# A change to a kernel

A Trainium2 kernel in raw Bass. Each change is traced through the code before it is run; then its result is given, and at the end why.

## The inputs

From the reference program:

~~~python
D_MODEL = 1024
BATCH = 1
SEQ = 256
DEPTH = 2
DEC_BATCH = 1
DEC_SEQ = 64
PAST_LEN = 512
CHUNK = 64
N_HEADS = 8
HEAD_DIM = 64
D_ATTN = N_HEADS * HEAD_DIM
IDX_HEADS = 8
IDX_DIM = 64
TOPK_MAX = 256
D_CONF = 512
CONF_WIDTH = 31
D_SC = 512
SC_WIDTH = 3
N_BRANCH = 3
D_BRANCH = 512
D_FF = 2816
N_EXPERTS = 8
TOP_K_EXPERTS = 2
D_FF_EXPERT = 1408
N_DENSE = (DEPTH + 1) // 2
N_MOE = DEPTH // 2
EPS = 1e-6
SPLIT_SIZES = (D_ATTN, HEAD_DIM, HEAD_DIM, IDX_HEADS * IDX_DIM, IDX_DIM, IDX_HEADS,
               2 * D_CONF, 3 * D_SC, N_BRANCH * D_MODEL)
D_IN = D_ATTN + 2 * HEAD_DIM + IDX_HEADS * IDX_DIM + IDX_DIM + IDX_HEADS + 2 * D_CONF + 3 * D_SC + N_BRANCH * D_MODEL
kernel_name = "streaming_hybrid_dsa_conformer_shortconv"
~~~

The reference program's inputs, by name, type and shape:

~~~text
x_prompt: float32 [1, 256, 1024]
x_sample: float32 [1, 64, 1024]
cache_k: float32 [2, 1, 512, 64]
cache_v: float32 [2, 1, 512, 64]
cache_idx_k: float32 [2, 1, 512, 64]
state_conv_conformer: float32 [2, 1, 30, 512]
state_conv_short: float32 [2, 1, 2, 512]
c_prompt: float32 [1, 1024]
c_sample: float32 [1, 1024]
w_ada: float32 [2, 1024, 6144]
b_ada: float32 [2, 6144]
g_norm_mix: float32 [2, 1024]
g_norm_ffn: float32 [2, 1024]
w_in: float32 [2, 1024, 6856]
w_dw_conf: float32 [2, 31, 512]
b_dw_conf: float32 [2, 512]
ln_conf_g: float32 [2, 512]
ln_conf_b: float32 [2, 512]
w_dw_short: float32 [2, 3, 512]
w_branch: float32 [2, 3, 512, 1024]
w_out: float32 [2, 1024, 1024]
w_ffn_in: float32 [1, 1024, 5632]
w_ffn_out: float32 [1, 2816, 1024]
w_router: float32 [1, 1024, 8]
b_router: float32 [1, 8]
w_exp_in: float32 [1, 8, 1024, 2816]
w_exp_out: float32 [1, 8, 1408, 1024]
g_final: float32 [1024]
~~~

## The kernel

This version passes the check below. Parts that the changes do not touch are left out, as marked.

~~~python
from contextlib import ExitStack
import numpy as np
import concourse.bass as bass
from concourse import mybir
F32 = mybir.dt.float32
U32 = mybir.dt.uint32
I32 = mybir.dt.int32
ALU = mybir.AluOpType
ACT = mybir.ActivationFunctionType
AX = mybir.AxisListType.X
P = 128
D = 1024
DC = D // P
TP, TS = 256, 64
T = TP + TS
TW = T + TS
DEPTH = 2
# ... lines 18 to 20 left out
NH, HD = 8, 64
# ... lines 22 to 27 left out
DFF, DFE, NE = 2816, 1408, 8
FC, EC = DFF // P, DFE // P
# ... lines 30 to 41 left out
TAKEN = float(np.float32(-3e38))
# ... lines 43 to 45 left out
UC_P, UC_S = CH, 2 * CH + TP
US_P, US_S = SH, 2 * SH + TP
R_BADA, R_GMIX, R_GFFN, R_BDW, R_LNG, R_LNB, R_WSH, R_GFIN, R_C = 0, 48, 56, 64, 68, 72, 76, 88, 96
# ... lines 49 to 54 stand in the diff
    stages = [("ada", 0, 24, 0), ("ada", 1, 24, 0)]
    for l in range(DEPTH):
        stages += [("qkv", l, 7, 0), ("glu", l, 4, 1), ("cxs", l, 4, 1), ("bgate", l, 2, 0), ("gates", l, 12, 0),
                   ("short", l, 4, 1), ("attn", l, 4, 1), ("conf", l, 4, 1), ("out", l, 4, 1)]
# ... lines 59 to 65 stand in the diff
        t += count * uses_tmp
    return first, tmp
def build(nc, x_prompt, x_sample, cache_k, cache_v, cache_idx_k, state_conv_conformer, state_conv_short,
# ... lines 69 to 72 left out
    first, tmp_before = plan()
    ADA_CHUNKS = 2 * 24
    with ExitStack() as ctx:
        def sb(name, shape, dt=F32):
            return ctx.enter_context(nc.sbuf_tensor(name, shape, dt))
        def sem(name):
            return ctx.enter_context(nc.semaphore(name))
        xT = sb("xT", [P, DC, T])
        hT = sb("hT", [P, DC, T])
        tok = sb("tok", [P, 3 * D])
# ... lines 83 to 103 left out
        tmp = sb("tmp", [P, 2, 2, T])
# ... lines 105 to 108 left out
        vec = sb("vec", [P, DEPTH, NROWS])
        dwc = sb("dwc", [P, DEPTH, CW * BC])
        cT = sb("cT", [P, DC, 2])
        mods = sb("mods", [P, DEPTH, 48, 2])
        gain = sb("gain", [P, DEPTH, 2, DC, 2])
        hist = sb("hist", [P, DEPTH, BC, CH + SH])
        ident = sb("ident", [P, P])
        ones = sb("ones", [P, P])
        top8 = sb("top8", [P, 8])
        iws = sb("iws", [P, 3, NH])
        nmax = sb("nmax", [P, 2])
        psums = sb("psums", [P, 2])
# ... lines 121 to 128 stand in the diff
        comb = sb("comb", [P, 3, NE])
        comb2 = sb("comb2", [P, NE])
        rsc = sb("rsc", [P, 8])
# ... lines 132 to 142 stand in the diff
        confT = qT
        shortT = u_short[:, :, :].rearrange("p a b -> p (a b)")[:, 0:BC * T].rearrange("p (a b) -> p a b", a=BC)
        rel = merged[:, :, :].rearrange("p a b -> p (a b)")[:, 0:1920].rearrange("p (a b) -> p a b", a=2)
        sq = merged
        acc = merged
        mmp = ctx.enter_context(nc.psum_tensor("mmp", [P, 4, 512], F32))
        lg = ctx.enter_context(nc.psum_tensor("lg", [P, 1024], F32))
        px = ctx.enter_context(nc.psum_tensor("px", [P, 512], F32))
        py = ctx.enter_context(nc.psum_tensor("py", [P, 512], F32))
        consts_ready = sem("consts_ready")
        w_full = [sem(f"w_full{i}") for i in range(SLOTS)]
        chunk_done = sem("chunk_done")
        pair_evac = sem("pair_evac")
        tmp_ready = sem("tmp_ready")
        tmp_free = sem("tmp_free")
# ... lines 158 to 161 left out
        pro_tr = sem("pro_tr")
        pro_copied = sem("pro_copied")
        c_ready = sem("c_ready")
        mods_ready = sem("mods_ready")
# ... lines 166 to 201 left out
        hid_ready = sem("hid_ready")
        rt_done = sem("rt_done")
# ... lines 204 to 211 stand in the diff
        y_stored = sem("y_stored")
        dve_step = sem("dve_step")
        pool_step = sem("pool_step")
        w3 = {"in": w_in.rearrange("l (c p) n -> l p c n", p=P),
              "ada": w_ada.rearrange("l (c p) n -> l p c n", p=P),
# ... lines 217 to 222 left out
        def slot_view(slot, k, n):
            return ring[:, slot, 0:k * n].rearrange("p (k n) -> p k n", k=k)
# ... lines 225 to 228 left out
        def _(sp):
            def load(n, parts, it=None, per=SLOTS):
                if it is not None:
                    sp.wait_ge(chunk_done, it * per + (n - SLOTS + 1))
                elif n >= SLOTS:
                    sp.wait_ge(chunk_done, n - SLOTS + 1)
                assert len(parts) == 2
                for dst, src in parts:
                    sp.dma_start(dst, src).then_inc(w_full[n % SLOTS], 16)
            def halves(v, src, k):
                return [(v[:, 0:k // 2], src[:, 0:k // 2]), (v[:, k // 2:k], src[:, k // 2:k])]
            def cols(n, src, c0, k=DC, width=2 * P):
                return halves(slot_view(n % SLOTS, k, width), src[:, :, c0:c0 + width], k)
            def two_blocks(n, src, ca, cb, k=DC):
                v = slot_view(n % SLOTS, k, 2 * P)
                return [(v[:, :, 0:P], src[:, :, ca:ca + P]), (v[:, :, P:2 * P], src[:, :, cb:cb + P])]
# ... lines 245 to 258 left out
            for l in range(DEPTH):
# ... lines 260 to 290 left out
                if l % 2 == 0:
                    n0 = first["ffn_in", l]
                    with sp.Fori(0, FC // SLOTS) as it:
                        for k in range(SLOTS):
                            load(n0 + k, dyn_two(n0 + k, w3["ffn_in"][l // 2], it * (SLOTS * P) + P * k, DFF), it)
                    for k in range(FC - FC % SLOTS, FC):
                        load(n0 + k, two_blocks(n0 + k, w3["ffn_in"][l // 2], P * k, DFF + P * k))
                    n0 = first["ffn_out", l]
                    with sp.Fori(0, DC // SLOTS) as it:
                        for k in range(SLOTS):
# ... lines 301 to 321 stand in the diff
            for l in range(DEPTH):
                pool.wait_ge(pro_copied, 14)
# ... lines 324 to 329 left out
                for stage, buf, op, os in (("glu", u_conf, UC_P, UC_S), ("cxs", u_short, US_P, US_S)):
                    for j in range(BC):
                        t = tmp_before[stage, l] + j
                        pool.wait_ge(tmp_ready, t + 1)
# ... lines 334 to 337 left out
                        nc.gpsimd.sem_inc(tmp_free, 1)
        @block.tensor
        def _(pe):
            def group(out, pairs, **kw):
                for i, (a, b) in enumerate(pairs):
                    ins = nc.tensor.matmul(out, a, b, start=(i == 0), stop=(i == len(pairs) - 1), **kw)
                return ins
            def w_wait(n, it=None):
                if it is None:
                    pe.wait_ge(w_full[n % SLOTS], 32 * (n // SLOTS + 1))
                else:
                    pe.wait_ge(w_full[n % SLOTS], it * 32 + 32 * (n // SLOTS + 1))
# ... lines 350 to 355 left out
            def pair_chunk(n, rhs, k=DC, blocks=((0, P), (P, P)), it=None, each=None, width=2 * P):
# ... lines 357 to 365 left out
                ins.then_inc(chunk_done, 1)
            def norm_sums(k):
                pe.wait_ge(sq_ready, k + 1)
                group(py[:, 0:T], [(ones[:], sq[:, c, :]) for c in range(DC)]).then_inc(sum_ready, 1)
            def h_rhs(i):
                return hT[:, i, :]
            def h_each(k):
                return lambda i: pe.wait_ge(h_ready, DC * k + i + 1)
            batch = [0]
            def pro(trs):
                b = batch[0]
                batch[0] += 1
                if b >= 4:
                    pe.wait_ge(pro_copied, b - 3)
# ... lines 380 to 386 stand in the diff
                               (b[:, P:P + CW * BC], vrows[0:CW * BC, l, 1, :], CW * BC)])
            pe.wait_ge(x_loaded, 32)
            for t in range(3):
                m = P if t < 2 else TS
                for g in range(2):
                    pro(lambda b: [(b[:, j * P:j * P + m], x_tok[0:m, t, (4 * g + j) * P:(4 * g + j + 1) * P], m)
                                   for j in range(4)])
            pe.wait_ge(caches_loaded, 16 * 14)
            for l in range(DEPTH):
                for m in range(2):
                    pro(lambda b: [(b[:, j * P:(j + 1) * P], craw[:, l, m, j, :], P) for j in range(4)])
# ... lines 398 to 415 stand in the diff
                pair_chunk(n, h_rhs, blocks=((0, P),), width=P, each=h_each(2 * l))
                pair_chunk(n + 1, h_rhs, blocks=((0, P),), width=P)
# ... lines 418 to 421 left out
                pe.wait_ge(pair_evac, n + 3 - ADA_CHUNKS + 1)
                for t in range(3):
                    bank = (lg[:, 0:512], lg[:, 512:1024], px)[t]
# ... lines 425 to 449 left out
                for s, (buf, c0, w) in enumerate(((u_conf, UC_P + TP - CH, CH), (u_conf, UC_S + TS - CH, CH),
                                                  (u_short, US_P + TP - SH, SH), (u_short, US_S + TS - SH, SH))):
                    bank = (lg[:, 0:512], lg[:, 512:1024], px, py)[s]
# ... lines 453 to 536 left out
                if l % 2 == 0:
# ... lines 538 to 543 left out
                    n0 = first["ffn_in", l]
# ... lines 545 to 549 left out
                    pe.wait_ge(hid_ready, FC)
# ... lines 551 to 553 left out
                else:
                    for c in range(DC):
                        pe.wait_ge(h_ready, DC * (2 * l + 1) + c + 1)
                    pe.wait_ge(router_loaded, 32)
                    for t in range(3):
                        m = P if t < 2 else TS
                        ts = slice(t * P, t * P + m)
# ... lines 561 to 593 stand in the diff
                t, g = b // 2, b % 2
                m = P if t < 2 else TS
                if b >= 4:
                    pe.wait_ge(y_copied, b - 3)
                for j in range(4):
                    ins = nc.tensor.transpose(mmp[0:m, b % 4, j * P:(j + 1) * P], hT[:, 4 * g + j, t * P:t * P + m],
                                              ident[:])
                ins.then_inc(y_tr, 1)
        @block.scalar
        def _(act):
            copy = nc.scalar.copy
# ... lines 605 to 615 left out
            act.dma_start(x_tok[:, 0:2, :], x_prompt[0].rearrange("(t p) d -> p t d", p=P)).then_inc(x_loaded, 16)
            act.dma_start(x_tok[0:TS, 2, :], x_sample[0]).then_inc(x_loaded, 16)
            for l in range(DEPTH):
                for m, cache in enumerate((cache_k, cache_idx_k)):
                    src = cache[l, 0].rearrange("(k p) d -> p k d", p=P)
                    for r in range(2):
                        act.dma_start(craw[:, l, m, :, r * HD:(r + 1) * HD], src).then_inc(caches_loaded, 16)
# ... lines 623 to 625 left out
            act.dma_start(wr[:], w_router[0].rearrange("(c p) e -> p c e", p=P)).then_inc(router_loaded, 16)
            act.dma_start(br[:], b_router[0:1, :]).then_inc(router_loaded, 16)
            act.wait_ge(pro_copied, 1)
# ... lines 629 to 634 stand in the diff
                act.wait_ge(ms_ready, k + 1)
                nc.scalar.activation(std[:], var[:], ACT.Sqrt).then_inc(std_ready, 1)
                for c in range(DC):
                    act.wait_ge(xn_ready, DC * k + c + 1)
                    for s, ts in enumerate((slice(0, TP), slice(TP, T))):
                        b = shift_of(c, s)
                        ins = nc.scalar.activation(hT[:, c, ts], hT[:, c, ts], ACT.Identity, scale=gain_of(c, s),
                                                   bias=0.0 if b is None else b)
                    ins.then_inc(h_ready, 1)
            def chunk_wait(n, it=None, per=SLOTS):
                act.wait_ge(chunk_done, n + 1 if it is None else it * per + (n + 1))
            def pair(n, b, m=P):
                return mmp[0:m, 2 * (n % 2) + b, 0:T]
            def to_tmp(n, t, f0, f1, it=None):
                chunk_wait(n, it)
                if it is not None:
                    act.wait_ge(tmp_free, it * SLOTS + (t - 1))
                elif t >= 2:
                    act.wait_ge(tmp_free, t - 1)
                ins = nc.scalar.activation(tmp[:, t % 2, 0, :], pair(n, 0), f0)
                if f1 is not None:
                    ins = nc.scalar.activation(tmp[:, t % 2, 1, :], pair(n, 1), f1)
                ins.then_inc(tmp_ready, 1)
                act.wait_ge(tmp_ready, (t + 1) if it is None else it * SLOTS + (t + 1))
                act.sem_inc(pair_evac, 1)
            for l in range(DEPTH):
                def gain_of(which):
                    return lambda c, s: gain[:, l, which, c, s:s + 1]
# ... lines 663 to 669 stand in the diff
                copy(kT[:, 0:T], pair(n, 0))
                copy(kT[:, T:TW], pair(n, 0)[:, TP:T])
                copy(kTs[:, l, PAST:NKS], pair(n, 0)[:, TP:T]).then_inc(pair_evac, 1)
                n += 1
                chunk_wait(n)
                copy(ikT[:, 0:T], pair(n, 0))
                copy(ikT[:, T:TW], pair(n, 0)[:, TP:T])
                copy(ikTs[:, l, PAST:NKS], pair(n, 0)[:, TP:T]).then_inc(pair_evac, 1)
                for j in range(2):
# ... lines 679 to 682 left out
                    ins.then_inc(pair_evac, 1)
# ... lines 684 to 688 left out
                for t in range(3):
                    act.wait_ge(kv_tr, 3 * l + t + 1)
                    bank = (lg[:, 0:512], lg[:, 512:1024], px)[t]
# ... lines 692 to 785 left out
                for c in range(BC):
                    ins = nc.scalar.activation(confT[:, c, :], hT[:, c, :], ACT.Silu,
                                               scale=vec[:, l, R_LNG + c:R_LNG + c + 1],
                                               bias=vec[:, l, R_LNB + c:R_LNB + c + 1])
# ... lines 790 to 794 left out
                if l % 2 == 0:
                    n0, t0 = first["ffn_in", l], tmp_before["ffn_in", l]
# ... lines 797 to 799 left out
                    for k in range(FC - FC % SLOTS, FC):
                        to_tmp(n0 + k, t0 + k, ACT.Silu, ACT.Copy)
                    n0, t0 = first["ffn_out", l], tmp_before["ffn_out", l]
                    with act.Fori(0, DC // SLOTS) as it:
                        for k in range(SLOTS):
                            to_tmp(n0 + k, t0 + k, ACT.Copy, None, it)
                else:
# ... lines 807 to 827 stand in the diff
                if t < 2:
                    act.dma_start(y_prompt[0, t * P:(t + 1) * P, :], x_tok[:, t, :]).then_inc(y_stored, 16)
                else:
                    act.dma_start(y_sample[0], x_tok[0:TS, t, :]).then_inc(y_stored, 16)
            act.wait_ge(y_stored, 48)
            act.wait_ge(stored, 16 * 10 * DEPTH)
        @block.vector
        def _(dve):
            V = nc.vector
            steps = [0]
            def link(ins):
                steps[0] += 1
                ins.then_inc(dve_step, 1)
                dve.wait_ge(dve_step, steps[0])
            b = 0
            def pro(dst, src):
                nonlocal b
                dve.wait_ge(pro_tr, b + 1)
                if not isinstance(dst, list):
                    dst, src = [dst], [src]
                for i, (d, s) in enumerate(zip(dst, src)):
                    ins = V.tensor_copy(d, s(mmp[:, b % 4, :]))
                ins.then_inc(pro_copied, 1)
                b += 1
            for l in range(DEPTH):
                dve.wait_ge(pro_tr, b + 1)
                link(V.tensor_copy(vec[:, l, :], mmp[:, b % 4, 0:NROWS]))
                V.tensor_copy(dwc[:, l, :], mmp[:, b % 4, P:P + CW * BC]).then_inc(pro_copied, 1)
                b += 1
            for t in range(3):
                m = P if t < 2 else TS
# ... lines 859 to 861 left out
            for l in range(DEPTH):
                for dst in (kTs, ikTs):
# ... lines 864 to 879 stand in the diff
                V.tensor_scalar(var[:], py[:, 0:T], 1.0 / D, EPS, ALU.mult, ALU.add).then_inc(ms_ready, 1)
                dve.wait_ge(std_ready, k + 1)
                link(V.reciprocal(rstd[:], std[:]))
                for c in range(DC):
                    V.tensor_tensor(hT[:, c, :], xT[:, c, :], rstd[:], ALU.mult).then_inc(xn_ready, 1)
# ... lines 885 to 887 left out
            for l in range(DEPTH):
# ... lines 889 to 904 left out
                for a, z, k in score_areas:
                    for r in range(k // 8):
                        src = score if r == 0 else work
# ... lines 908 to 1017 left out
                if l % 2 == 0:
                    t0 = tmp_before["ffn_in", l]
                    def gate_up(t, f, wait_to):
                        dve.wait_ge(tmp_ready, wait_to)
                        V.tensor_tensor(f, tmp[:, t % 2, 0, :], tmp[:, t % 2, 1, :], ALU.mult).then_inc(hid_ready, 1)
                    with dve.Fori(0, FC // SLOTS) as it:
                        for k in range(SLOTS):
                            f = hid[:, bass.ds(it * SLOTS + k, 1), :].rearrange("p a t -> p (a t)")
                            gate_up(t0 + k, f, it * SLOTS + (t0 + k + 1))
                            dve.wait_ge(hid_ready, it * SLOTS + (k + 1))
                            dve.sem_inc(tmp_free, 1)
                    for k in range(FC - FC % SLOTS, FC):
                        gate_up(t0 + k, hid[:, k, :], t0 + k + 1)
                        dve.wait_ge(hid_ready, k + 1)
                        dve.sem_inc(tmp_free, 1)
                    t0 = tmp_before["ffn_out", l]
                    for k in range(DC):
                        dve.wait_ge(tmp_ready, t0 + k + 1)
                        add_to_x(k, tmp[:, (t0 + k) % 2, 0, :], 1).then_inc(tmp_free, 1)
# ... lines 1037 to 1045 stand in the diff
                        link(V.max(out=top8[0:m, :], in_=rl[0:m, t, :]))
                        link(V.max_index(out=idx_u[0:m, :], in_max=top8[0:m, :], in_values=rl[0:m, t, :]))
# ... lines 1048 to 1085 stand in the diff
                dve.sem_inc(x_ready, 1)
            norm(4)
            for b in range(6):
                t, g = b // 2, b % 2
                m = P if t < 2 else TS
                dve.wait_ge(y_tr, b + 1)
                V.tensor_copy(x_tok[0:m, t, g * 512:(g + 1) * 512], mmp[0:m, b % 4, :]).then_inc(y_copied, 1)
# ... lines 1093 to 1115 left out
~~~

## The check

Each version is built for the chip and then run in the instruction-level simulator with its race detector on. The run must end, and the outputs must be finite and agree with the reference within bounds. A version can fail by a data race, a semaphore race, a deadlock, NaN or inf, wrong values, a read of memory that it has not written, or a refusal by the build. The simulator fills memory that was never written with NaN and refuses most reads of bytes that still belong to an earlier tile.

## Change 1, to the kernel above

~~~diff
--- before.py
+++ after.py
@@ -49,6 +49,9 @@
 NROWS = 112
 SLOTS = 4
 SLOT = 2 * EC * P
+NP = (2 * T - NE) // P + NE
+CPP = 18
+GW = (512, 512, DFE - 1024)
 NUNITS = 12
 def plan():
     first, tmp, n, t = {}, {}, 0, 0
@@ -59,7 +62,7 @@
         if l % 2 == 0:
             stages += [("ffn_in", l, FC, 1), ("ffn_out", l, DC, 1)]
         else:
-            stages += [("moe", l, 16, 1)]
+            stages += [("moe", l, CPP, 0)]
     for name, l, count, uses_tmp in stages:
         first[name, l], tmp[name, l] = n, t
         n += count
@@ -121,8 +124,11 @@
         prec = sb("prec", [P, 2])
         wr = sb("wr", [P, DC, NE])
         br = sb("br", [1, NE])
-        iota_i = sb("iota_i", [P, NE], I32)
-        iota_f = sb("iota_f", [P, NE])
+        iota_i = sb("iota_i", [P, P], I32)
+        iota_f = sb("iota_f", [P, P])
+        upper = sb("upper", [P, P])
+        pass_i = sb("pass_i", [P, NP + 2], I32)
+        wslot = sb("wslot", [P, 1])
         idx_u = sb("idx_u", [P, 8], U32)
         idx_f = sb("idx_f", [P, 8])
         rl = sb("rl", [P, 3, NE])
@@ -132,11 +138,30 @@
         x_tok = tok[:, :].rearrange("p (t d) -> p t d", t=3)
         st_out = tok[:, 0:4 * DB].rearrange("p (s d) -> p s d", s=4)
         kvtok = tok[:, 4 * DB:4 * DB + 3 * 328].rearrange("p (t d) -> p t d", t=3)
-        comb_bc = tok[:, 0:NE * T].rearrange("p (e t) -> p e t", e=NE)
+        h_tok = x_tok
         wide_flat = wide[:, :, :].rearrange("p a b -> p (a b)")
         vrows = wide_flat[:, 0:DEPTH * 256].rearrange("p (l m c) -> p l m c", l=DEPTH, m=2)
+        modrow = wide_flat[:, 4608:4608 + DEPTH * 1536].rearrange("p (l n) -> p l n", l=DEPTH)
         craw = wide_flat[:, 512:512 + DEPTH * 1024].rearrange("p (l m k c) -> p l m k c", l=DEPTH, m=2, k=4)
         hraw = wide_flat[:, 2560:2560 + DEPTH * 1024].rearrange("p (l m c) -> p l m c", l=DEPTH, m=2)
+        xg = wide_flat[:, 0:1024].rearrange("p (c s) -> p c s", c=DC)
+        hid_tok = wide_flat[:, 1024:1024 + DFE]
+        hidT = wide_flat[:, 2432:2432 + DFE].rearrange("p (f s) -> p f s", f=EC)
+        y = wide_flat[:, 3840:4864]
+        S = wide_flat[:, 4864:5248].rearrange("p (t s) -> p t s", t=3)
+        ST = wide_flat[:, 5248:5248 + T]
+        NPT = NP + 1
+        small = wide_flat[:, 5600:7680]
+        def table(at, *dims):
+            n = int(np.prod(dims))
+            v = small[:, at:at + n]
+            return v if len(dims) == 1 else v.rearrange("p (a b) -> p a b", a=dims[0])
+        member, rank = table(0, 3, NE), table(24, 3, NE)
+        count, npass, cum = table(48, NE), table(56, NE), table(64, NE)
+        ended, picked = table(80, NPT, NE), table(192, NPT, NE)
+        pass_e, pass_start, pass_base = table(304, NPT), table(320, NPT), table(336, NPT)
+        prod = small[:, 360:360 + 3 * NPT * NE].rearrange("p (t a e) -> p t a e", t=3, a=NPT)
+        row_rank, row_in, row_w = table(700, 3, NPT), table(740, 3, NPT), table(780, 3, NPT)
         gates = wide
         hid = wide
         attnT = iqT[:, :, 0:T]
@@ -204,8 +229,24 @@
         rt_d = sem("rt_d")
         rt_e = sem("rt_e")
         comb_ready = sem("comb_ready")
-        cb_done = sem("cb_done")
-        cb_copied = sem("cb_copied")
+        ada_evac = sem("ada_evac")
+        mod_tr = sem("mod_tr")
+        ht_tr = sem("ht_tr")
+        ht_copied = sem("ht_copied")
+        rank_done = sem("rank_done")
+        tables_ready = sem("tables_ready")
+        s_ready = sem("s_ready")
+        xg_done = sem("xg_done")
+        xg_ready = sem("xg_ready")
+        silu_ready = sem("silu_ready")
+        hg_ready = sem("hg_ready")
+        hid_tr = sem("hid_tr")
+        hidT_ready = sem("hidT_ready")
+        st2_tr = sem("st2_tr")
+        st2_ready = sem("st2_ready")
+        yslot_ready = sem("yslot_ready")
+        sc2_done = sem("sc2_done")
+        sc2_added = sem("sc2_added")
         y_ready = sem("y_ready")
         y_tr = sem("y_tr")
         y_copied = sem("y_copied")
@@ -301,21 +342,37 @@
                             load(n0 + k, dyn_cols(n0 + k, w3["ffn_out"][l // 2], it * (SLOTS * P) + P * k, FC, P), it)
                 else:
                     n0 = first["moe", l]
-                    with sp.Fori(0, NE) as e:
+                    sp.wait_ge(tables_ready, 1)
+                    total = sp.value_load(pass_i[0:1, NP + 1:NP + 2], min_val=5, max_val=NP)
+                    with sp.Fori(0, total) as p:
+                        e = sp.value_load(pass_i[0:1, bass.ds(p, 1)], min_val=0, max_val=NE - 1)
                         win_e = w3["exp_in"][l // 2, bass.ds(e, 1)].rearrange("e p c n -> (e p) c n")
                         wout_e = w3["exp_out"][l // 2, bass.ds(e, 1)].rearrange("e p c n -> (e p) c n")
-                        for k in range(EC):
-                            load(n0 + k, two_blocks(n0 + k, win_e, P * k, DFE + P * k), e, 16)
-                        for k in range(4):
-                            n = n0 + EC + k
-                            load(n, cols(n, wout_e, 2 * P * k, EC), e, 16)
+                        k = 0
+                        for g, w in enumerate(GW):
+                            for c0 in (512 * g, DFE + 512 * g):
+                                for r in range(0, DC, 4):
+                                    v = slot_view((n0 + k) % SLOTS, 4, w)
+                                    load(n0 + k, halves(v, win_e[:, r:r + 4, c0:c0 + w], 4), p, 20)
+                                    k += 1
+                        for f in range(0, EC, 2):
+                            m = min(2, EC - f)
+                            v = slot_view((n0 + k) % SLOTS, m, D)
+                            src = wout_e[:, f:f + m, :]
+                            load(n0 + k, [(v[:, :, h * 512:(h + 1) * 512], src[:, :, h * 512:(h + 1) * 512])
+                                          for h in range(2)], p, 20)
+                            k += 1
         @block.gpsimd
         def _(pool):
             nc.gpsimd.memset(ident[:], 0.0).then_inc(pool_step, 1)
             nc.gpsimd.memset(ones[:], 1.0).then_inc(consts_ready, 1)
             nc.gpsimd.memset(u_conf[:, :, 0:CH], 0.0).then_inc(consts_ready, 1)
-            nc.gpsimd.iota(iota_i[:], pattern=[[1, NE]], base=0, channel_multiplier=0).then_inc(pool_step, 1)
-            pool.wait_ge(pool_step, 2)
+            nc.gpsimd.memset(modrow, 0.0).then_inc(consts_ready, 1)
+            nc.gpsimd.memset(upper[:], 1.0).then_inc(pool_step, 1)
+            nc.gpsimd.iota(iota_i[:], pattern=[[1, P]], base=0, channel_multiplier=0).then_inc(pool_step, 1)
+            pool.wait_ge(pool_step, 3)
+            nc.gpsimd.affine_select(out=upper[:], in_=upper[:], compare_op=ALU.is_gt, fill=0.0, base=0,
+                                    pattern=[[1, P]], channel_multiplier=-1).then_inc(consts_ready, 1)
             nc.gpsimd.tensor_copy(iota_f[:], iota_i[:]).then_inc(consts_ready, 1)
             nc.gpsimd.affine_select(out=ident[:], in_=ident[:], compare_op=ALU.not_equal, fill=1.0, base=0,
                                     pattern=[[-1, P]], channel_multiplier=1).then_inc(consts_ready, 1)
@@ -380,7 +437,7 @@
                 for out, in_, k in trs(mmp[:, b % 4, :]):
                     ins = nc.tensor.transpose(out, in_, ident[0:k, 0:k])
                 ins.then_inc(pro_tr, 1)
-            pe.wait_ge(consts_ready, 4)
+            pe.wait_ge(consts_ready, 6)
             pe.wait_ge(rows_loaded, 16 * 26)
             for l in range(DEPTH):
                 pro(lambda b: [(b[:, 0:NROWS], vrows[0:NROWS, l, 0, :], NROWS),
@@ -398,18 +455,28 @@
                 pro(lambda b: [(b[:, j * 32:j * 32 + CH], hraw[0:CH, l, 0, j * P:(j + 1) * P], CH) for j in range(4)]
                     + [(b[:, j * 32 + CH:j * 32 + 32], hraw[0:SH, l, 1, j * P:(j + 1) * P], SH) for j in range(4)])
             pe.wait_ge(c_ready, 1)
-            def ada_chunk(n, out, it):
-                w_wait(n, it)
-                v = slot_view(n % SLOTS, DC, 2 * P)
-                for b in range(2):
-                    ins = group(out(b), [(v[:, i, b * P:(b + 1) * P], cT[:, i, :]) for i in range(DC)])
-                ins.then_inc(chunk_done, 1)
-            for l in range(DEPTH):
-                acc_bank = (px, py)[l]
+            for l in range(DEPTH):
                 n0 = first["ada", l]
                 with pe.Fori(0, 24 // SLOTS) as it:
                     for k in range(SLOTS):
-                        ada_chunk(n0 + k, lambda b: acc_bank[:, bass.ds(it * (4 * SLOTS) + (4 * k + 2 * b), 2)], it)
+                        n = n0 + k
+                        w_wait(n, it)
+                        if l == 0:
+                            pe.wait_ge(ada_evac, it * SLOTS + 1) if k == 0 else None
+                        else:
+                            pe.wait_ge(ada_evac, it * SLOTS + (n - SLOTS + 2))
+                        v = slot_view(n % SLOTS, DC, 2 * P)
+                        ins = group(mmp[32 * k:32 * k + 2, k, 0:2 * P], [(cT[:, i, :], v[:, i, :]) for i in range(DC)])
+                        ins.then_inc(chunk_done, 1)
+                pe.wait_ge(ada_evac, n0 + 25)
+                for b in range(3):
+                    bank = (lg[:, 0:512], lg[:, 512:1024], px)[b]
+                    if l:
+                        pe.wait_ge(mods_ready, 1)
+                    for q in range(4):
+                        ins = nc.tensor.transpose(bank[:, q * P:(q + 1) * P],
+                                                  modrow[:, l, (4 * b + q) * P:(4 * b + q + 1) * P], ident[:])
+                    ins.then_inc(mod_tr, 1)
             for l in range(DEPTH):
                 norm_sums(2 * l)
                 n = first["qkv", l]
@@ -561,33 +628,101 @@
                         ins = group(px[0:m, t * NE:(t + 1) * NE],
                                     [(hT[:, c, ts], wr[:, c, :]) for c in range(DC)] + [(ones[0:1, 0:m], br[0:1, :])])
                     ins.then_inc(rt_done, 1)
+                    for b in range(6):
+                        t, g = b // 2, b % 2
+                        m = P if t < 2 else TS
+                        if b >= 4:
+                            pe.wait_ge(ht_copied, b - 3)
+                        for j in range(4):
+                            ins = nc.tensor.transpose(mmp[0:m, b % 4, j * P:(j + 1) * P],
+                                                      hT[:, 4 * g + j, t * P:t * P + m], ident[:])
+                        ins.then_inc(ht_tr, 1)
                     pe.wait_ge(comb_ready, 1)
-                    for e in range(NE):
-                        if e >= 2:
-                            pe.wait_ge(cb_copied, e - 1)
-                        o = (e % 2) * 512
-                        for t in range(3):
-                            m = P if t < 2 else TS
-                            ins = nc.tensor.matmul(lg[:, o + t * P:o + t * P + m],
-                                                   comb[0:m, t, e:e + 1].broadcast_to([m, P]), ident[0:m, 0:m],
-                                                   start=True, stop=True)
-                        ins.then_inc(cb_done, 1)
+                    rows = (P, P, TS)
+                    for t in range(3):
+                        m = rows[t]
+                        group(py[0:m, t * NE:(t + 1) * NE], [(upper[0:m, 0:m], member[0:m, t, :])]
+                              + [(ones[:, 0:m], member[:, b, :]) for b in range(t)])
+                    group(py[:, 3 * NE:4 * NE], [(ones[0:rows[t], :], member[0:rows[t], t, :])
+                                                 for t in range(3)]).then_inc(rank_done, 1)
+                    pe.wait_ge(tables_ready, 1)
+                    total = pe.value_load(pass_i[0:1, NP + 1:NP + 2], min_val=5, max_val=NP)
+                    def gather():
+                        for c in range(DC):
+                            ins = group(lg[:, c * P:(c + 1) * P],
+                                        [(h_tok[0:rows[t], t, c * P:(c + 1) * P], S[0:rows[t], t, :])
+                                         for t in range(3)])
+                        ins.then_inc(xg_done, 1)
+                    scatter_banks = (lg[:, 0:T], lg[:, 512:512 + T], px[:, 0:T], py[:, 0:T])
+                    def scatter(done):
+                        for c in range(DC):
+                            if c >= 4:
+                                pe.wait_ge(sc2_added, done + (c - 3))
+                            nc.tensor.matmul(scatter_banks[c % 4], y[:, c * P:(c + 1) * P], ST, start=True,
+                                             stop=True).then_inc(sc2_done, 1)
+                    def hid_transposes(b):
+                        bank = (px, py, px)[b]
+                        for f in range(4 * b, min(4 * b + 4, EC)):
+                            ins = nc.tensor.transpose(bank[:, (f % 4) * P:(f % 4 + 1) * P],
+                                                      hid_tok[:, f * P:(f + 1) * P], ident[:])
+                        ins.then_inc(hid_tr, 1)
+                    pe.wait_ge(ht_copied, 6)
+                    pe.wait_ge(s_ready, 1)
+                    gather()
                     n0 = first["moe", l]
-                    with pe.Fori(0, NE) as e:
-                        for k in range(15):
+                    with pe.Fori(0, total) as p:
+                        def weights(k):
+                            fills = 5 if k % 4 < 2 else 4
                             n = n0 + k
-                            fills = 4 if n % SLOTS != (n0 + 15) % SLOTS else 3
-                            pe.wait_ge(w_full[n % SLOTS], e * (32 * fills) + 32 * (n // SLOTS + 1))
-                            pe.wait_ge(pair_evac, e * 15 + (n - ADA_CHUNKS - (k > 0)))
-                            kk, src = (DC, hT) if k < EC else (EC, hid)
-                            v = slot_view(n % SLOTS, kk, 2 * P)
-                            for b in range(2):
-                                for i in range(kk):
-                                    if k == EC and b == 0:
-                                        pe.wait_ge(hid_ready, e * EC + (FC + i + 1))
-                                    ins = nc.tensor.matmul(mmp[:, 2 * (k % 2) + b, 0:T], v[:, i, b * P:(b + 1) * P],
-                                                           src[:, i, :], start=(i == 0), stop=(i == kk - 1))
-                            ins.then_inc(chunk_done, 1 if k < 14 else 2)
+                            pe.wait_ge(w_full[n % SLOTS], p * (32 * fills) + 32 * (n // SLOTS + 1))
+                            return (n0 + k) % SLOTS
+                        pe.wait_ge(xg_ready, p + 1)
+                        k = 0
+                        for g, w in enumerate(GW):
+                            for role in range(2):
+                                bank = mmp[:, 2 * (g % 2) + role, 0:w]
+                                if role == 0:
+                                    if g == 1:
+                                        pe.wait_ge(yslot_ready, p + 1)
+                                    else:
+                                        pe.wait_ge(hg_ready, p * 3 + 1) if g == 2 else pe.wait_ge(yslot_ready, p + 1)
+                                for r in range(0, DC, 4):
+                                    v = slot_view(weights(k), 4, w)
+                                    for i in range(4):
+                                        ins = nc.tensor.matmul(bank, xg[:, r + i, :], v[:, i, :],
+                                                               start=(r + i == 0), stop=(r + i == DC - 1))
+                                    ins.then_inc(chunk_done, 1)
+                                    k += 1
+                            if g == 0:
+                                scatter(p * DC)
+                                pe.wait_ge(sc2_added, p * DC + DC)
+                                for t in range(3):
+                                    ins = nc.tensor.transpose(py[:, t * P:t * P + rows[t]], S[0:rows[t], t, :],
+                                                              ident[0:rows[t], 0:rows[t]])
+                                group(px[:, 0:1], [(S[0:rows[t], t, :], row_w[0:rows[t], t, bass.ds(p, 1)])
+                                                   for t in range(3)]).then_inc(st2_tr, 1)
+                        pe.wait_ge(st2_ready, p + 1)
+                        pe.wait_ge(hg_ready, p * 3 + 2)
+                        hid_transposes(0)
+                        hid_transposes(1)
+                        pe.wait_ge(s_ready, p + 2)
+                        gather()
+                        pe.wait_ge(hg_ready, p * 3 + 3)
+                        pe.wait_ge(hidT_ready, p * 3 + 1)
+                        hid_transposes(2)
+                        for f0 in range(0, EC, 2):
+                            v = slot_view(weights(k), min(2, EC - f0), D)
+                            for f in range(f0, min(f0 + 2, EC)):
+                                if f % 4 == 0:
+                                    pe.wait_ge(hidT_ready, p * 3 + (f // 4 + 1))
+                                for h in range(2):
+                                    ins = nc.tensor.matmul(mmp[:, 2 + h, :], hidT[:, f, :],
+                                                           v[:, f - f0, h * 512:(h + 1) * 512],
+                                                           start=(f == 0), stop=(f == EC - 1))
+                            ins.then_inc(chunk_done, 1 if f0 + 2 < EC else 3)
+                            k += 1
+                    pe.wait_ge(yslot_ready, total + 1)
+                    scatter(total * DC)
             norm_sums(4)
             pe.wait_ge(h_ready, DC * 5)
             for b in range(6):
@@ -629,6 +764,15 @@
             for s in range(2):
                 ins = nc.scalar.activation(cT[:, :, s], vec[:, 0, R_C + 8 * s:R_C + 8 * s + 8], ACT.Silu)
             ins.then_inc(c_ready, 1)
+            act.wait_ge(consts_ready, 6)
+            act.sem_inc(ada_evac, 1)
+            for l in range(DEPTH):
+                n0 = first["ada", l]
+                with act.Fori(0, 24 // SLOTS) as it:
+                    for k in range(SLOTS):
+                        act.wait_ge(chunk_done, it * SLOTS + (n0 + k + 1))
+                        rows = slice(32 * k, 32 * k + 2)
+                        copy(modrow[rows, l, bass.ds(it * 256, 256)], mmp[rows, k, 0:256]).then_inc(ada_evac, 1)
             def norm(k, gain_of, shift_of):
                 act.wait_ge(x_ready, k + 1)
                 nc.scalar.activation(sq[:], xT[:], ACT.Square).then_inc(sq_ready, 1)
@@ -663,7 +807,7 @@
                 def shift_of(which):
                     return lambda c, s: mods[:, l, 24 * which + c, s:s + 1]
                 if l == 0:
-                    act.wait_ge(mods_ready, 1)
+                    act.wait_ge(mods_ready, DEPTH)
                 norm(2 * l, gain_of(0), shift_of(0))
                 n = first["qkv", l]
                 chunk_wait(n)
@@ -807,21 +951,44 @@
                     act.wait_ge(rt_d, 1)
                     nc.scalar.activation(rsc[:, 3:6], rsc[:, 0:3], ACT.Exp).then_inc(rt_e, 1)
                     act.wait_ge(stored, 16 * 10 * DEPTH)
-                    for e in range(NE):
-                        act.wait_ge(cb_done, e + 1)
-                        copy(comb_bc[:, e, :], lg[:, (e % 2) * 512:(e % 2) * 512 + T]).then_inc(cb_copied, 1)
-                    n0, t0 = first["moe", l], tmp_before["moe", l]
-                    with act.Fori(0, NE) as e:
-                        for k in range(15):
-                            t = t0 + k
-                            act.wait_ge(chunk_done, e * 16 + (n0 + k + 1))
-                            act.wait_ge(tmp_free, e * 15 + (t - (k > 0)))
-                            nc.scalar.activation(tmp[:, k % 2, 0, :], mmp[:, 2 * (k % 2), 0:T],
-                                                 ACT.Silu if k < EC else ACT.Copy)
-                            nc.scalar.activation(tmp[:, k % 2, 1, :], mmp[:, 2 * (k % 2) + 1, 0:T],
-                                                 ACT.Copy).then_inc(tmp_ready, 1)
-                            act.wait_ge(tmp_ready, e * 15 + (t + 1))
-                            act.sem_inc(pair_evac, 1)
+                    for b in range(6):
+                        t, g = b // 2, b % 2
+                        m = P if t < 2 else TS
+                        act.wait_ge(ht_tr, b + 1)
+                        copy(h_tok[0:m, t, g * 512:(g + 1) * 512], mmp[0:m, b % 4, :]).then_inc(ht_copied, 1)
+                    act.wait_ge(tables_ready, 1)
+                    total = act.value_load(pass_i[0:1, NP + 1:NP + 2], min_val=5, max_val=NP)
+                    def gathered():
+                        copy(xg, lg[:, :].rearrange("p (c s) -> p c s", c=DC)).then_inc(xg_ready, 1)
+                    def hid_copy(b):
+                        w = min(4, EC - 4 * b)
+                        copy(hidT[:, 4 * b:4 * b + w, :],
+                             (px, py, px)[b][:, 0:w * P].rearrange("p (f s) -> p f s", f=w)).then_inc(hidT_ready, 1)
+                    act.wait_ge(xg_done, 1)
+                    gathered()
+                    n0 = first["moe", l]
+                    with act.Fori(0, total) as p:
+                        for g, w in enumerate(GW):
+                            act.wait_ge(chunk_done, p * 20 + (n0 + 4 * g + 2))
+                            nc.scalar.activation(hid_tok[:, 512 * g:512 * g + w], mmp[:, 2 * (g % 2), 0:w],
+                                                 ACT.Silu).then_inc(silu_ready, 1)
+                            if g == 0:
+                                act.wait_ge(st2_tr, p + 1)
+                                copy(ST, py[:, 0:T])
+                                copy(wslot[:], px[:, 0:1]).then_inc(st2_ready, 1)
+                        for b in range(2):
+                            act.wait_ge(hid_tr, p * 3 + (b + 1))
+                            hid_copy(b)
+                        act.wait_ge(xg_done, p + 2)
+                        gathered()
+                        act.wait_ge(hid_tr, p * 3 + 3)
+                        hid_copy(2)
+                        act.wait_ge(chunk_done, p * 20 + (n0 + 20))
+                        act.wait_ge(st2_ready, p + 1)
+                        for h in range(2):
+                            ins = nc.scalar.activation(y[:, h * 512:(h + 1) * 512], mmp[:, 2 + h, :], ACT.Copy,
+                                                       scale=wslot[:, 0:1])
+                        ins.then_inc(yslot_ready, 1)
             norm(4, lambda c, s: vec[:, 0, R_GFIN + c:R_GFIN + c + 1], lambda c, s: None)
             for t in range(3):
                 act.wait_ge(y_copied, 2 * (t + 1))
@@ -864,16 +1031,22 @@
                     pro(dst[:, l, 0:PAST], lambda s: s)
                 pro(hist[:, l, :, :], lambda s: s[:, 0:P].rearrange("p (j t) -> p j t", j=4))
             for l in range(DEPTH):
-                dve.wait_ge(chunk_done, first["ada", l] + 24)
-                bank = (px, py)[l]
-                bias = vec[:, l, R_BADA:R_BADA + 48].unsqueeze(2).broadcast_to([P, 48, 2])
-                link(V.tensor_tensor(mods[:, l, :, :], bank[:, 0:96].rearrange("p (j s) -> p j s", s=2), bias, ALU.add))
+                for b in range(3):
+                    dve.wait_ge(mod_tr, 3 * l + b + 1)
+                    bank = (lg[:, 0:512], lg[:, 512:1024], px)[b].rearrange("p (q g w) -> p q g w", q=4, g=4)
+                    for q in range(4):
+                        i, h = (4 * b + q) // 2, q % 2
+                        j = slice(8 * i + h, 8 * i + h + 7, 2)
+                        ins = V.tensor_tensor(mods[:, l, j, :], bank[:, q, :, 0:2],
+                                              vec[:, l, R_BADA:R_BADA + 48][:, j].unsqueeze(2).broadcast_to([P, 4, 2]),
+                                              ALU.add)
+                link(ins)
                 for w, r in ((0, R_GMIX), (1, R_GFFN)):
                     link(V.tensor_scalar(gain[:, l, w, :, :], mods[:, l, 24 * w + 8:24 * w + 16, :], 1.0, None, ALU.add))
                     link(V.tensor_tensor(gain[:, l, w, :, :], gain[:, l, w, :, :],
                                          vec[:, l, r:r + 8].unsqueeze(2).broadcast_to([P, DC, 2]), ALU.mult))
+                dve.sem_inc(mods_ready, 1)
             dve.wait_ge(pro_copied, 14)
-            dve.sem_inc(mods_ready, 1)
             dve.sem_inc(x_ready, 1)
             def norm(k):
                 dve.wait_ge(sum_ready, k + 1)
@@ -1037,9 +1210,8 @@
                     dve.wait_ge(tmp_free, t0 + DC)
                 else:
                     dve.wait_ge(rt_done, 1)
-                    link(V.memset(comb[:], 0.0))
+                    link(V.memset(small, 0.0))
                     link(V.memset(rsc[:], 0.0))
-                    tops = []
                     for t in range(3):
                         m = P if t < 2 else TS
                         link(V.tensor_copy(rl[0:m, t, :], px[0:m, t * NE:(t + 1) * NE]))
@@ -1048,38 +1220,87 @@
                         link(V.tensor_copy(idx_f[0:m, 2 * t:2 * t + 2], idx_u[0:m, 0:2]))
                         link(V.tensor_tensor(rsc[0:m, t:t + 1], top8[0:m, 1:2], top8[0:m, 0:1], ALU.subtract))
                     dve.sem_inc(rt_d, 1)
+                    iota8 = iota_f[:, 0:NE]
+                    for t in range(3):
+                        m = P if t < 2 else TS
+                        link(V.tensor_scalar(member[0:m, t, :], iota8[0:m, :], idx_f[0:m, 2 * t:2 * t + 1], None,
+                                             ALU.is_equal))
+                        link(V.tensor_scalar(comb2[0:m, :], iota8[0:m, :], idx_f[0:m, 2 * t + 1:2 * t + 2], None,
+                                             ALU.is_equal))
+                        link(V.tensor_tensor(member[0:m, t, :], member[0:m, t, :], comb2[0:m, :], ALU.add))
+                    dve.sem_inc(comb_ready, 1)
                     dve.wait_ge(rt_e, 1)
+                    link(V.memset(comb[:], 0.0))
                     link(V.tensor_scalar(rsc[:, 0:3], rsc[:, 3:6], 1.0, None, ALU.add))
                     link(V.reciprocal(rsc[:, 0:3], rsc[:, 0:3]))
                     link(V.tensor_tensor(rsc[:, 3:6], rsc[:, 3:6], rsc[:, 0:3], ALU.mult))
                     for t in range(3):
                         m = P if t < 2 else TS
-                        link(V.tensor_scalar(comb[0:m, t, :], iota_f[0:m, :], idx_f[0:m, 2 * t:2 * t + 1],
+                        link(V.tensor_scalar(comb[0:m, t, :], iota8[0:m, :], idx_f[0:m, 2 * t:2 * t + 1],
                                              rsc[0:m, t:t + 1], ALU.is_equal, ALU.mult))
-                        link(V.tensor_scalar(comb2[0:m, :], iota_f[0:m, :], idx_f[0:m, 2 * t + 1:2 * t + 2],
+                        link(V.tensor_scalar(comb2[0:m, :], iota8[0:m, :], idx_f[0:m, 2 * t + 1:2 * t + 2],
                                              rsc[0:m, 3 + t:4 + t], ALU.is_equal, ALU.mult))
                         link(V.tensor_tensor(comb[0:m, t, :], comb[0:m, t, :], comb2[0:m, :], ALU.add))
-                    dve.sem_inc(comb_ready, 1)
+                    dve.wait_ge(rank_done, 1)
+                    link(V.tensor_copy(rank, py[:, 0:3 * NE].rearrange("p (t e) -> p t e", t=3)))
+                    link(V.tensor_copy(count, py[:, 3 * NE:4 * NE]))
+                    link(V.tensor_scalar(npass, count, 0.5, None, ALU.is_gt))
+                    for more in range(1, (T + P - 1) // P):
+                        link(V.tensor_scalar(cum, count, P * more + 0.5, None, ALU.is_gt))
+                        link(V.tensor_tensor(npass, npass, cum, ALU.add))
+                    link(V.tensor_tensor_scan(cum, ones[:, 0:NE], npass, 0.0, ALU.mult, ALU.add))
+                    pass_no = iota_f[:, 0:NPT]
+                    def over_e(ap):
+                        return ap.unsqueeze(2).broadcast_to([P, NPT, NE])
+                    def over_p(ap):
+                        return ap.unsqueeze(1).broadcast_to([P, NPT, NE])
+                    link(V.tensor_tensor(ended, over_p(cum), over_e(pass_no), ALU.is_le))
+                    link(V.tensor_reduce(pass_e, ended, AX, ALU.add))
+                    link(V.tensor_tensor(picked, ended, over_p(npass), ALU.mult))
+                    link(V.tensor_reduce(pass_start, picked, AX, ALU.add))
+                    link(V.tensor_tensor(pass_base, pass_no, pass_start, ALU.subtract))
+                    link(V.tensor_scalar(pass_base, pass_base, float(P), -1.0, ALU.mult, ALU.add))
+                    link(V.tensor_copy(pass_i[:, 0:NPT], pass_e))
+                    link(V.tensor_copy(pass_i[:, NPT:NPT + 1], cum[:, NE - 1:NE]))
+                    link(V.tensor_tensor(picked, over_p(iota8), over_e(pass_e), ALU.is_equal))
+                    for dst, src in ((row_rank, rank), (row_in, member), (row_w, comb)):
+                        for t in range(3):
+                            link(V.tensor_tensor(prod[:, t], picked, over_p(src[:, t, :]), ALU.mult))
+                        link(V.tensor_reduce(dst, prod, AX, ALU.add))
+                    base3 = pass_base.unsqueeze(1).broadcast_to([P, 3, NPT])
+                    link(V.tensor_tensor(row_rank, row_rank, base3, ALU.subtract))
+                    link(V.tensor_tensor(row_rank, row_rank, row_in, ALU.mult))
+                    link(V.tensor_scalar(row_rank, row_rank, -1.0, None, ALU.add))
+                    dve.sem_inc(tables_ready, 1)
+                    total = dve.value_load(pass_i[0:1, NP + 1:NP + 2], min_val=5, max_val=NP)
+                    def select_slots(p):
+                        for t in range(3):
+                            r = row_rank[:, t, 0:1] if p is None else row_rank[:, t, bass.ds(p + 1, 1)]
+                            ins = V.tensor_scalar(S[:, t, :], iota_f[:], r, None, ALU.is_equal)
+                        ins.then_inc(s_ready, 1)
+                    select_slots(None)
+                    link(V.memset(ST, 0.0))
                     link(V.memset(acc[:], 0.0))
-                    dve.wait_ge(cb_copied, NE)
-                    t0 = tmp_before["moe", l]
-                    with dve.Fori(0, NE) as e:
-                        for k in range(EC):
-                            dve.wait_ge(tmp_ready, e * 15 + (t0 + k + 1))
-                            V.tensor_tensor(hid[:, k, :], tmp[:, k % 2, 0, :], tmp[:, k % 2, 1, :],
-                                            ALU.mult).then_inc(hid_ready, 1)
-                            dve.wait_ge(hid_ready, e * EC + (FC + k + 1))
-                            dve.sem_inc(tmp_free, 1)
-                        cb = comb_bc[:, bass.ds(e, 1), :].broadcast_to([P, 2, T])
-                        for k in range(4):
-                            dve.wait_ge(tmp_ready, e * 15 + (t0 + EC + k + 1))
-                            both = tmp[:, (EC + k) % 2, :, :]
-                            V.tensor_tensor(both, both, cb, ALU.mult).then_inc(dve_step, 1)
-                            dve.wait_ge(dve_step, e * 4 + (steps[0] + k + 1))
-                            dst = acc[:, 2 * k:2 * k + 2, :]
-                            V.tensor_tensor(dst, dst, both, ALU.add).then_inc(tmp_free, 1)
-                    steps[0] += 4 * NE
-                    dve.wait_ge(tmp_free, t0 + 15 * NE)
+                    V.memset(y, 0.0).then_inc(yslot_ready, 1)
+                    def add_scattered(c, done):
+                        bank = (lg[:, 0:T], lg[:, 512:512 + T], px[:, 0:T], py[:, 0:T])[c % 4]
+                        dve.wait_ge(sc2_done, done + (c + 1))
+                        V.tensor_tensor(acc[:, c, :], acc[:, c, :], bank, ALU.add).then_inc(sc2_added, 1)
+                    n0 = first["moe", l]
+                    with dve.Fori(0, total) as p:
+                        for g, w in enumerate(GW):
+                            if g == 1:
+                                for c in range(DC):
+                                    add_scattered(c, p * DC)
+                                dve.wait_ge(st2_tr, p + 1)
+                                select_slots(p)
+                            dve.wait_ge(chunk_done, p * 20 + (n0 + 4 * g + 4))
+                            dve.wait_ge(silu_ready, p * 3 + (g + 1))
+                            h = hid_tok[:, 512 * g:512 * g + w]
+                            V.tensor_tensor(h, h, mmp[:, 2 * (g % 2) + 1, 0:w], ALU.mult).then_inc(hg_ready, 1)
+                    for c in range(DC):
+                        add_scattered(c, total * DC)
+                    dve.wait_ge(sc2_added, total * DC + DC)
                     for j in range(DC):
                         ins = add_to_x(j, acc[:, j, :], 1)
                     link(ins)
~~~

### Trace

1. Hunks in order.
- Constants: NP = 632//128 + 8 = 12, CPP = 18, GW = (512, 512, 384). The moe stage becomes 18 chunks and no tmp.
- SBUF: wider iota_i/iota_f, new upper, pass_i, wslot. New views of wide: modrow, xg, hid_tok, hidT, y, S, ST, small. h_tok is a view of tok.
- Semaphores: cb_* removed, 18 new ones.
- sp: a loop over `total` passes with a loaded expert number.
- pool: modrow memset, upper, a wider iota.
- PE prologue: consts_ready 6; ada matmuls move from px/py to mmp banks 0..3, then modrow transposes into lg and px.
- PE moe: ht transposes, ranks, gather, scatter, hidden transposes.
- ACT: ada evacuation into modrow; moe copies.
- DVE: mods from transposes; routing tables; passes.

2. Views. modrow is 4608:7680, and hraw ends at 2560 + 2048 = 4608. xg ends at 1024, hid_tok at 2432, hidT at 3840, y at 4864, S at 5248, ST at 5568, and small starts at 5600. Inside small, prod is 360..672 and row_rank is 700..739. Nothing overlaps. SBUF growth is about 1.5 KiB, and the total cannot be formed.

3. Constants on pool. Increments of consts_ready are ones, u_conf, modrow, upper, iota_f, ident = 6, matching the wait. pool_step reaches 3 before the selects. Any later uses of pool_step are left out and carry no verdict here.

4. Is each mmp bank free at the first ada matmul? The prologue batches are vec/dwc b = 0, 1; x b = 2..7; caches b = 8..11; hist b = 12, 13. Each goes to `mmp[:, b % 4, :]`, and PE waits `pro_copied, b - 3` only for b >= 4. At b = 13 it waits for 10, so the DVE copies of b = 10, 11, 12, 13 (banks 2, 3, 0, 1) may still be pending.
The next PE lines are `pe.wait_ge(c_ready, 1)`, then `w_wait(n, it)`, and for l = 0, k = 0 `pe.wait_ge(ada_evac, it * SLOTS + 1)`. Then the matmul writes `mmp[32 * k:32 * k + 2, k, 0:2 * P]`.

5. Does any of those waits carry the copies? c_ready is incremented by ACT after `act.wait_ge(pro_copied, 1)`, which covers only b = 0. The first ada_evac increment follows `act.wait_ge(consts_ready, 6)`, which comes from pool. w_full[0] >= 32 comes from sp DMAs of chunk 0, with no chunk_done wait for n < 4. `dve.wait_ge(pro_copied, 14)` is on DVE itself, and pool's similar wait signals nothing here. So PE knows pro_copied >= 10 and no more.
At it = 0, k = 0 the matmul writes bank 0, partitions 0:2, columns 0:256, while DVE's `pro(hist[:, l, :, :], ...)` for b = 12 reads bank 0, columns 0:128, all partitions. k = 1 meets b = 13 in bank 1, k = 2 meets b = 10 in bank 2 (columns 0:512), and k = 3 meets b = 11 in bank 3. For k = 1..3 at l = 0 there is no evac wait at all. Before the change these matmuls wrote px and py, so no such wait was needed. The Trainium skill's PSUM page says that TensorE and VectorE on one bank and quadrant at once collide with an error. This pair is unordered.

6. The rest of ada. ada_evac after chunk j is j + 2. For l = 1, n = 24 the wait is 22, chunk 20, the last user of that bank. The loop's end waits n0 + 25, chunk 23 or 47. Transposed block q holds chunk 4i + g, half h, giving mods row 8i + 2g + h, which `slice(8 * i + h, 8 * i + h + 7, 2)` matches. Values hold.

7. Moe slots. n0 = 48 + 45 + 30 + 45 = 168, so slot 0 first. Slots 0 and 1 get 5 fills a pass, slots 2 and 3 get 4; `fills` agrees. chunk_done grows 17 + 3 = 20 a pass. Pass 1, k = 0 loads slot 0 after n0 + 17, chunk 16's completion; k = 1 waits 18, which arrives only with chunk 17's +3. Views of 2048 elements fit a slot of 2816.

8. Tables. With rank exclusive, base is 128k - 1, so row_rank is rank - 128k for members and -1 otherwise. The index p + 1 is at most 12, inside NPT = 13. A pass number equal to total gives pass_e = 8 and an empty S. Rows 64:128 of t = 2 take old finite py data from norm_sums, multiplied by row_in = 0. total lies in 5..12.

9. Moe banks. Gate/up banks 0, 1 are reused at g = 2 after hg_ready 3p + 1. Banks 2, 3 wait for yslot_ready p + 1. Their reuse for the output follows hg_ready 3p + 3. px and py: scatter is drained by sc2_added p*8 + 8, then st2_ready, then hidT_ready 3p + 1 guards the second px use. lg: the gather follows sc2_added, and the next scatter follows xg_ready. ST is rewritten after st2_tr, y after chunk_done n0 + 20. S is rewritten by DVE after st2_tr p + 1. yslot_ready starts from DVE and continues from ACT, ordered through PE's wait. The ht transposes into mmp are ordered by tmp_ready, x_ready and h_ready.

10. Forecast. The moe part closes at the places traced. The certain gap is in the prologue: ada matmuls write mmp banks 0..3 with only pro_copied >= 10 known, against DVE reads of batches 10..13. The race detector should report it before any later effect. Wrong values in hist or ikTs would only be the consequence.

Verdict before the run: it fails with a data race (chance of passing: 10 in 100).

### Result

The version failed with a data race.

~~~text
PsumBankConflict: PSUM bank conflict (core 0): DVE READ(mmp) and the earlier PE WRITE(mmp) both use PSUM bank 0, partitions 0-31, and nothing orders them: the earlier instruction is PE instruction #66 and engine DVE is only synchronized with PE instructions through #52.
Prior Instruction I-1050 :  PE Matmult out=[dt.float32@mmp_set:[[2048, 2], [1, 256]]] in=[dt.float32@ring_set+1280:[[11264, 128], [1, 256]], dt.float32@cT_set+10:[[16, 128], [1, 2]]] start_tensor_calc=False stop_tensor_calc=False tile_size=(128, 32) tile_position=(0, 0) 
Current Instruction I-5166 : DVE TensorCopy wait:S[pro_tr]>=13 out=[dt.float32@ikTs_set+576:[[1152, 128], [1, 512]]] in=[dt.float32@mmp_set:[[2048, 128], [1, 512]]]  update:S[pro_copied]++1
~~~

## Trying a fix

Step 5 of the trace names this gap: the PE write to `mmp` bank 0 at k = 0 against the DVE read at `pro_tr` >= 13, batch 12. The printed target, `ikTs`, shows that batch 12 is layer 1's index cache rather than `hist`. PE needs `pro_copied` at 14.

~~~diff
--- before.py
+++ after.py
@@ -456,4 +456,5 @@
                     + [(b[:, j * 32 + CH:j * 32 + 32], hraw[0:SH, l, 1, j * P:(j + 1) * P], SH) for j in range(4)])
             pe.wait_ge(c_ready, 1)
+            pe.wait_ge(pro_copied, 14)
             for l in range(DEPTH):
                 n0 = first["ada", l]
~~~

Two row batches, six input batches and six cache and history batches make 14, so the wait covers the last reader of all four banks. DVE makes these copies before any wait on the ada results, so no cycle forms. Later ada writes already follow `ada_evac`. The remaining risk is a second fault in the untested routing passes, such as a bank pair or a region of `wide` whose earlier user is in left-out lines. Chance of passing: 72 in 100.

The patched version passed the check.

The pass confirms that the added wait cures the race in the simulator; the patched version was not run on a chip. It keeps the whole change. The first matmul, in bank 0, needs only a count of 13, so waiting for 14 gives up its possible overlap with the copy of b = 13; the second, in bank 1, needs 14. No other printed place calls for the same mend.

## Why change 1 failed

A rotation wait of `b - 3` guards only the batches that it counts, so a new writer of the same banks has to be ordered after the last copy out of each bank that it writes, by its own wait or through another one. Before the change the ada matmuls wrote px and py, which the prologue batches did not use.

A chip can be harmed: by the Trainium skill's PSUM page, TensorE writing and VectorE reading one bank and quadrant at once raises an error and the reader mostly gets wrong data. A late copy would also take overwritten values in the cells written (not run).

The trace in hindsight. The forecast was right; steps 4 and 5 decided it, with engines, batch number, bank and cause as in the message, though step 5 names the wrong copy for b = 12.

Step 4 is false in "caches b = 8..11" and "hist b = 12, 13": DVE does both caches, then hist, for each l, so hist is b = 10 and 13, and b = 12 is `ikTs`.

Step 5 is therefore false in giving b = 12 to `pro(hist[:, l, :, :], ...)`, in "reads bank 0, columns 0:128" (the message prints 512) and in "b = 10 in bank 2 (columns 0:512)", which is hist, columns 0:128.

Step 2's "Nothing overlaps" is false by its own numbers: modrow 4608:7680 covers part of y, all of S, ST and small; it is last read in the prologue, before they are written.

The patched version's pass settles, for this check only, what steps 2 and 3 left open: the SBUF total and any later uses of `pool_step`.

To carry over. When a change moves matmuls into PSUM banks that an earlier rotating phase used, check that the last copies out of every bank are waited for: a rotation wait of b - 3 leaves the last four batches open.
